# A change to a kernel

A Trainium2 kernel in Tile. Each change is traced through the code before it is run; then its result is given, and at the end why.

## The inputs

From the reference program:

~~~python
D_MODEL = 1024
BATCH = 1
SEQ = 2048
DEPTH = 1
HEAD_A = 64
N_HEADS_A = 8
C_A = N_HEADS_A * HEAD_A
R_DECAY = 64
R_ICLR = 64
R_VRES = 32
GN_EPS = HEAD_A * 1e-5
C_B = 512
CONV_W = 3
C_C = 512
POOL_WINDOWS = (2, 4, 8, 16)
N_POOL_GROUPS = 4
G_C = C_C // N_POOL_GROUPS
N_BRANCH = 3
BRANCH_W = 512
NORM_EPS = 1e-6
N_RWKV_IN = 4 * C_A + R_DECAY + R_ICLR
N_CONV_IN = 4 * C_B
N_POOL_IN = 2 * C_C
N_GATE_IN = N_BRANCH * D_MODEL
N_IN = N_RWKV_IN + N_CONV_IN + N_POOL_IN + N_GATE_IN
kernel_name = 'hybrid_rwkv7_shortconv_pool_gated_parallel'
_drawn_inputs = setup_inputs
def setup_inputs(seed: int = 0) -> dict:
    key = jax.random.key(seed)
    ks = iter(jax.random.split(key, 32))
    nrm = lambda shape, scale: scale * jax.random.normal(next(ks), shape, jnp.float32)
    uni = lambda shape, lo, hi: jax.random.uniform(next(ks), shape, jnp.float32, lo, hi)
    L = DEPTH
    Lv = DEPTH - 1
    return {
        'x': nrm((BATCH, SEQ, D_MODEL), 1.0),
        'pre_norm_w': 1.0 + nrm((L, D_MODEL), 0.1),
        'post_norm_w': 1.0 + nrm((L, D_MODEL), 0.1),
        'w_in': nrm((L, D_MODEL, N_IN), D_MODEL ** -0.5),
        'mu_shift': uni((L, N_RWKV_IN), 0.0, 1.0),
        'rwkv_w0': uni((L, C_A), -6.0, -1.0),
        'rwkv_w_up': nrm((L, R_DECAY, C_A), 0.1 * R_DECAY ** -0.5),
        'rwkv_a0': nrm((L, C_A), 0.1),
        'rwkv_a_up': nrm((L, R_ICLR, C_A), R_ICLR ** -0.5),
        'rwkv_k_k': 0.85 + nrm((L, C_A), 0.05),
        'rwkv_k_a': 1.0 + nrm((L, C_A), 0.05),
        'rwkv_r_k': nrm((L, N_HEADS_A, HEAD_A), 0.1),
        'rwkv_gn_w': 1.0 + nrm((L, C_A), 0.1),
        'rwkv_gn_b': nrm((L, C_A), 0.02),
        'vres_down': nrm((Lv, D_MODEL, R_VRES), D_MODEL ** -0.5),
        'vres_mu': uni((Lv, R_VRES), 0.0, 1.0),
        'vres_v0': nrm((Lv, C_A), 0.1),
        'vres_up': nrm((Lv, R_VRES, C_A), R_VRES ** -0.5),
        'conv_w': nrm((L, CONV_W, C_B), CONV_W ** -0.5),
        'pool_w': nrm((L, N_POOL_GROUPS, G_C, G_C), G_C ** -0.5),
        'pool_scale': 1.0 + nrm((L, C_C), 0.1),
        'w_branch': nrm((L, N_BRANCH, BRANCH_W, D_MODEL), BRANCH_W ** -0.5),
        'w_out': nrm((L, D_MODEL, D_MODEL), D_MODEL ** -0.5),
    }
def setup_inputs(seed=0):
    import zlib
    import numpy as np
    out = dict(_drawn_inputs(seed))
    spreads = {}
    factors = {'rwkv_w_up': 33.002, 'rwkv_a0': 4.165, 'rwkv_k_k': 8.262, 'rwkv_gn_b': 7.843}
    for name, (base, spread) in spreads.items():
        noise = np.random.default_rng([zlib.crc32(name.encode()), seed]).standard_normal(out[name].shape)
        drawn = base * np.exp(spread * noise) if base else spread * noise
        out[name] = __import__('jax').numpy.asarray(drawn.astype(out[name].dtype))
    for name, factor in factors.items():
        out[name] = (out[name] * factor).astype(out[name].dtype)
    return out
~~~

## The kernel

This version passes the check below. Parts that the changes do not touch are left out, as marked.

~~~python
import math
from contextlib import ExitStack
import concourse.bass as bass
import concourse.tile as tile
from concourse import mybir
from concourse.masks import make_identity
from concourse._compat import with_exitstack
F32 = mybir.dt.float32
F32R = mybir.dt.float32r
BF16 = mybir.dt.bfloat16
AF = mybir.ActivationFunctionType
ALU = mybir.AluOpType
AX = mybir.AxisListType
PSUM = bass.MemoryType.PSUM
P = 128
D = 1024
T = 2048
TH = 1024
BLK = 512
HK = 4
OPS = ("B11", "B21", "T2", "T1", "T3", "B22", "T4")
NB = TH // BLK
KT = D // P
C_A = 512
NCT = 4
# ... lines 26 to 29 left out
GN_EPS = 64 * 1e-5
# ... lines 31 to 37 left out
V_KA = 29
V_RK = 33
V_GNW = 37
V_GNB = 41
# ... lines 42 to 45 left out
def trunk_kernel(ctx, tc, x, pre_norm_w, post_norm_w, w_in, mu_shift, rwkv_w0, rwkv_w_up,
# ... lines 47 to 49 left out
    pe, act, dve, pool, sp = nc.tensor, nc.scalar, nc.vector, nc.gpsimd, nc.sync
# ... lines 51 to 56 left out
    cst = ctx.enter_context(tc.tile_pool(name="cst", bufs=1))
    hp_ = ctx.enter_context(tc.tile_pool(name="hT", bufs=7))
    wp = ctx.enter_context(tc.tile_pool(name="wp", bufs=3))
    wk = ctx.enter_context(tc.tile_pool(name="wk", bufs=6))
    xp = ctx.enter_context(tc.tile_pool(name="xp", bufs=3))
    rp = ctx.enter_context(tc.tile_pool(name="rp", bufs=1))
    ps = ctx.enter_context(tc.tile_pool(name="ps", bufs=4, space=PSUM))
    rD = tc.dram_tile([P, NCT, T], F32, name="rD")
    kD = tc.dram_tile([P, NCT, T], F32, name="kD")
    vD = tc.dram_tile([P, NCT, T], F32, name="vD")
    zD = tc.dram_tile([P, NCT, T], F32, name="zD")
    loraD = [tc.dram_tile([P, NCT, T], F32, name=f"lora{n}D") for n in range(2)]
    yD = [tc.dram_tile([P, NCT, T], F32, name=f"yD{n}") for n in range(3)]
# ... lines 70 to 72 left out
    hD = {o: tc.dram_tile([P, HK, BLK], F32, name=f"hD{o}") for o in OPS}
    wD = {o: tc.dram_tile([P, HK, BLK], F32, name=f"wD{o}") for o in OPS if o[0] == "T"}
    hR = {(0, 0): hD["B11"], (1, 0): hD["B21"], (1, 1): hD["B22"],
          (0, 1): tc.dram_tile([P, HK, BLK], F32, name="hDB12")}
    def mm_bank():
        return ps.tile([P, BLK], F32, tag="mm", name="mm")
    def rk_bank():
        return ps.tile([P, BLK], F32, tag="rk", name="rk")
    def work(name):
        return wk.tile([P, BLK + 16], F32, tag="wk", name=name)
    def bc(ap, axis, n):
        u = ap.unsqueeze(axis)
        shape = list(u.shape)
        shape[axis] = n
        return u.to_broadcast(shape)
    def half_of(h):
# ... lines 89 to 95 stand in the diff
    make_identity(nc, ident)
    mhalf = cst.tile([P, 8], F32, name="mhalf")
    pool.memset(mhalf, -0.5)
    x0 = [load_x(0, 0), load_x(4, 1)]
    prow = rp.tile([KT, P], F32, tag="sb", name="prow")
    sp.dma_start(prow, pre_norm_w[0].rearrange("(n p) -> n p", p=P))
    x0 += [load_x(1, 2), load_x(5, 3)]
    pvec = cst.tile([P, KT], F32, name="pvec")
    vec = cst.tile([P, V_N], F32, name="vec")
    def vcol(c):
        return vec[:, c:c + 1]
    def wsplit(src):
        hi = wp.tile([P, HK, P], F32R, tag="wh", name="wh")
        act.copy(hi, src)
        lo = wp.tile([P, HK, P], F32R, tag="wl", name="wl")
        pool.tensor_tensor(lo, src, hi.bitcast(F32), ALU.subtract)
        return hi, lo
    def raw_piece(src):
        w = wp.tile([P, HK, P], F32, tag="ws", name="ws", bufs=5)
        sp.dma_start(w, src)
# ... lines 116 to 122 left out
    def product(bank, wt, op, start, stop=True):
        (hi, lo), (th, tl) = wt, op
        for k in range(HK):
            pe.matmul(bank, hi[:, k, :], th[k], start=start and k == 0, stop=False, skip_group_check=True)
            pe.matmul(bank, hi[:, k, :], tl[k], start=False, stop=False, skip_group_check=True)
            pe.matmul(bank, lo[:, k, :], th[k], start=False, stop=stop and k == HK - 1, skip_group_check=True)
    sums = [pool, pool, pool, pool]
    def pair(ops, blocks, sink):
        a11, a21, a22, a12 = [raw_piece(blocks[n]) for n in (0, 2, 3, 1)]
        ba, bb = mm_bank(), mm_bank()
        product(ba, wsplit(a11), ops["B11"], True)
        p1 = work("p1")
        act.copy(p1[:, 16:], ba)
        sums[0].tensor_tensor(a11, a11, a21, ALU.subtract)
        yield
        product(bb, wsplit(a12), ops["B21"], True)
        dve.tensor_tensor(p1[:, 16:], p1[:, 16:], bb, ALU.add)
        s = wp.tile([P, HK, P], F32, tag="s", name="s", bufs=1)
# ... lines 141 to 145 left out
        act.copy(u2[:, 16:], ba)
        sums[2].tensor_tensor(a21, a21, a22, ALU.add)
        yield
        product(bb, wsplit(a21), ops["T1"], True)
        p5 = work("p5")
        act.copy(p5[:, 16:], bb)
# ... lines 152 to 154 left out
        u3 = work("u3")
        act.copy(u3[:, 16:], ba)
        dve.tensor_tensor(u3[:, 16:], u3[:, 16:], p5[:, 16:], ALU.add)
        sink(1, 1, u3[:, 16:], u3)
        yield
        product(bb, wsplit(a12), ops["B22"], False)
        dve.tensor_tensor(u2[:, 16:], u2[:, 16:], bb, ALU.add)
# ... lines 162 to 166 left out
    def single(ops, c, sink):
        a1, a2 = load_w(w_in, c)
        ba, bb = mm_bank(), mm_bank()
        product(ba, a1, ops["B11"], True)
        p1 = work("p1")
        act.copy(p1[:, 16:], ba)
        yield
        product(bb, a1, ops["T1"], True, False)
# ... lines 175 to 178 left out
        product(bb, a2, ops["B22"], False)
        dve.tensor_tensor(p1[:, 16:], p1[:, 16:], bb, ALU.add)
        second = sink(1, p1[:, 16:])
        yield
        yield from first
        yield from second
    def project(pieces, rhs_hi, rhs_lo, blocks):
        banks = [mm_bank() for _ in blocks]
        nk = 4 * len(pieces)
        for k in range(nk):
            hi, lo = pieces[k // 4]
            hi, lo = hi[:, k % 4, :], lo[:, k % 4, :]
            first, last = k == 0, k == nk - 1
            for bank, b in zip(banks, blocks):
                pe.matmul(bank, hi, rhs_hi(b, k), start=first, stop=False)
            for bank, b in zip(banks, blocks):
                pe.matmul(bank, hi, rhs_lo(b, k), start=False, stop=False)
            for bank, b in zip(banks, blocks):
                pe.matmul(bank, lo, rhs_hi(b, k), start=False, stop=last)
            if k % 2 == 1:
                yield
        return banks
    def new_op(o):
        hi = hp_.tile([P, HK, BLK], F32R, tag="hh", name=f"h{o}")
# ... lines 203 to 210 stand in the diff
        eng.tensor_tensor(op[1][k], t, op[0][k].bitcast(F32), ALU.subtract)
    def normalise(xs, dg=None):
        ss = xp.tile([P, 4], F32, tag="ss", name="ss")
        for q, xt in enumerate(xs):
            act.activation(rk_bank(), xt, AF.Square, accum_out=ss[:, q:q + 1])
        rstd(ss)
        if dg is not None:
            dve.tensor_scalar(dg, ident, ss[:, 3:4], None, ALU.mult)
            return
        for xt in xs:
            dve.tensor_scalar(xt, xt, ss[:, 3:4], None, ALU.mult)
    def transposed(xt, q, o, dg=None):
        bank = rk_bank()
        for k in range(HK):
            ks = slice(k * P, (k + 1) * P)
            if dg is None:
                pe.transpose(bank[:, ks], xt[:, ks], ident)
            else:
                pe.matmul(bank[:, ks], xt[:, ks], dg, start=True, stop=True)
        dve.tensor_tensor(o.rearrange("p (k t) -> p k t", k=HK), bank.rearrange("p (k t) -> p k t", k=HK),
                          bc(pvec[:, q * HK:(q + 1) * HK], 2, P), ALU.mult)
    LO = [pool if c == "p" else dve for c in "pdpdppddddd"]
    def first_ops(x0):
        ops = {o: (hp_.tile([P, HK, BLK], F32R, tag="hh", name=f"h{o}"),
                   hp_.tile([P, HK, BLK], F32R, tag="hl", name=f"l{o}")) for o in OPS}
        xs = dict(zip((0, 4, 1, 5), x0))
        pps = rk_bank()
        pe.transpose(pps[:, :KT], prow, ident[0:KT, 0:KT])
        dve.tensor_copy(pvec, pps[:, :KT])
        tiles, diag = {}, {}
        def fetch(j):
            for b in range(2):
                jj = j + 4 * b
                xt = xs[jj] if jj in xs else load_x(jj, 2 * j + b)
                tiles[j, b] = [xt[:, q * BLK:(q + 1) * BLK] for q in range(2)]
                dg = diag[j, b] = rp.tile([P, P], F32, tag=("sa", "sc")[b], name="dg")
                normalise(tiles[j, b], dg)
        fetch(0)
        for j in range(4):
            B = {}
            for b in range(2):
                for q in range(2):
                    t = flat(el("B"))
# ... lines 254 to 257 left out
            c0 = slice(j * P, (j + 1) * P)
            def put(o, t, eng):
                hi, lo = ops[o]
                t3 = t.rearrange("p (k t) -> p k t", k=HK)
                act.copy(hi[:, :, c0], t3)
                ins = eng.tensor_tensor(lo[:, :, c0], t3, hi[:, :, c0].bitcast(F32), ALU.subtract).ins
                if eng is pool:
                    last_lo[0] = ins
            t1, t2, t3, t4 = [flat(el("T")) for _ in range(4)]
# ... lines 267 to 270 left out
            LO[9].tensor_tensor(t2, t3, B[0, 0], ALU.add)
# ... lines 272 to 277 left out
        return {o: ([h[:, k, :] for k in range(HK)], [l[:, k, :] for k in range(HK)]) for o, (h, l) in ops.items()}
    def stage_ops(half):
        for j in range(TH // P):
            t0 = half * TH + j * P
            b, c0 = divmod(j, BLK // P)
            xs = []
            for q in range(2):
                xt = work("xt")[:, :BLK]
                sp.dma_start(xt, xT[t0:t0 + P, q * BLK:(q + 1) * BLK])
                xs.append(xt)
# ... lines 288 to 290 left out
            for q in range(2):
                t = work("hB")[:, :BLK]
                transposed(xs[q], q, t)
                sp.dma_start(hR[q, b][:, :, c0 * P:(c0 + 1) * P], t.rearrange("p (k t) -> p k t", k=HK))
            yield
        yield from stage_sums(lambda q, b, k, cs: hR[q, b][:, k, cs], hD)
    def stage_sums(block, dst):
        for k in range(2 * HK):
            k, cs = k // 2, slice(k % 2 * 256, k % 2 * 256 + 256)
            B = {}
            for q in range(2):
                t = work("hB")
                for b in range(2):
                    B[q, b] = t[:, b * 256:(b + 1) * 256]
                    sp.dma_start(B[q, b], block(q, b, k, cs))
            yield
            for o, out_, a, b in (("T1", B[0, 0], B[0, 1], B[0, 0]), ("T3", B[0, 1], B[1, 1], B[0, 1]),
                                  ("T2", B[1, 1], B[1, 1], B[0, 0]), ("T4", B[1, 0], B[1, 0], B[1, 1])):
                dve.tensor_tensor(out_, a, b, ALU.subtract)
                sp.dma_start(dst[o][:, k, cs], out_)
# ... lines 311 to 324 left out
    def prefetch_op(o, ks):
        for k in ks:
            t = early[o, k] = work("hB")[:, :BLK]
            sp.dma_start(t, hD[o][:, k, :])
    def load_op(o):
        op = new_op(o)
        for k in range(HK):
# ... lines 332 to 335 left out
    def rstd(ss):
        pool.tensor_tensor(ss[:, 2:3], ss[:, 0:1], ss[:, 1:2], ALU.add)
        pool.tensor_scalar(ss[:, 2:3], ss[:, 2:3], 1.0 / D, NORM_EPS, ALU.mult, ALU.add)
        pool.tensor_tensor(ss[:, 3:4], ss[:, 2:3], mhalf[:, 0:1], ALU.pow)
    def rwkv_cols(half, c, b, val):
        t0 = half * TH + b * BLK
        pm = work("pm")
        dve.tensor_copy(pm[:, 0:1], shc[:, c:c + 1])
        act.activation(pm[:, 1:BLK + 1], val, AF.Copy, scale=vcol(V_MU + c))
        dve.tensor_copy(shc[:, c:c + 1], pm[:, BLK:BLK + 1])
        sh = pm[:, 0:BLK]
        dve.scalar_tensor_tensor(sh, val, omu[:, c:c + 1], sh, ALU.mult, ALU.add)
        kind, i = divmod(c, NCT)
        if kind == 4:
            act.activation(sh[0:64], sh[0:64], AF.Tanh)
            return sh
        if kind == 3:
            sh = silu2(sh)
        sp.dma_start((rD, kD, vD, zD)[kind][:, i, t0:t0 + BLK], sh)
    def rwkv_pair(half, h, c):
        later = []
        def sink(e, b, val, _):
# ... lines 358 to 363 left out
        yield from in_pair(h, c * P, (c + 1) * P, sink)
    def rwkv_single(half, h, c):
        up = wp.tile([P, HK, P], F32, tag="ws", name="up", bufs=5)
        for n, w in enumerate((rwkv_w_up, rwkv_a_up)):
            sp.dma_start(up[half_of(n)], w[0].rearrange("k (i n) -> k i n", i=NCT))
        uh, ul = wsplit(up)
        def sink(b, val):
            t0 = half * TH + b * BLK
            sh = rwkv_cols(half, c, b, val)
            th, tl = [wp.tile([P, HK, P], F32R, tag=t, name=t).rearrange("p k n -> p (k n)") for t in ("wh", "wl")]
            act.copy(th, sh)
            dve.tensor_tensor(tl, sh, th.bitcast(F32), ALU.subtract)
            def products():
                for n, bias in enumerate((hw0, ha0)):
                    ns = half_of(n)
                    for i in range(NCT):
                        bank = mm_bank()
                        pe.matmul(bank, uh[ns, i, :], th[ns], start=True, stop=False)
                        pe.matmul(bank, uh[ns, i, :], tl[ns], start=False, stop=False)
                        pe.matmul(bank, ul[ns, i, :], th[ns], start=False, stop=True)
                        o = work("lo")[:, :BLK]
                        act.activation(o, bank, AF.Tanh, bias=bias[:, i:i + 1], scale=0.5)
                        sp.dma_start(loraD[n][:, i, t0:t0 + BLK], o)
                    yield
# ... lines 388 to 394 stand in the diff
        return flat(t).rearrange("p (i t) -> p i t", i=NCT)
    def ct(t):
        return flat(t).rearrange("p (a t) -> p a t", t=64)
    def c4(ap):
# ... lines 399 to 485 stand in the diff
        for q, (qs, bs_) in enumerate(quads):
            sp.dma_start(nd[q].rearrange("a s t -> s a t"), gn[qs, :, bs_])
# ... lines 488 to 513 stand in the diff
                c0 = u * 16 + g2 * 8
# ... lines 515 to 536 stand in the diff
            i_ = byv[q * 32:q * 32 + 16, :, 16:32]
            if q % 2:
                act.copy(o, i_)
            else:
                dve.tensor_copy(o, i_)
        T1 = rp.tile([P, 2 * NCT, 32], F32, tag="sc", name="T1")
# ... lines 543 to 634 stand in the diff
        dve.scalar_tensor_tensor(t, t, 1.0, val, ALU.add, ALU.mult)
        return t
    def conv_tile(half, h, i):
        def col(n):
            return OFF_CONV + n * 512 + i * P
        got, ys = {}, {}
        def conv(e, b, val, _):
            got[e, b] = val
            for b in range(NB):
                if b in ys or (0, b) not in got or (1, b) not in got or (b == 1 and 0 not in ys):
                    continue
                c, u = got[0, b], got[1, b]
                cu = work("cu")
                dve.tensor_copy(cu[:, 0:2], cvc[:, i, :])
                dve.tensor_tensor(cu[:, 2:BLK + 2], c, u, ALU.mult)
                dve.tensor_copy(cvc[:, i, :], cu[:, BLK:BLK + 2])
                act.activation(c, cu[:, 2:BLK + 2], AF.Copy, scale=qcv[:, 8 + i:9 + i])
                dve.scalar_tensor_tensor(c, cu[:, 1:BLK + 1], qcv[:, 4 + i:5 + i], c, ALU.mult, ALU.add)
                dve.scalar_tensor_tensor(c, cu[:, 0:BLK], qcv[:, i:i + 1], c, ALU.mult, ALU.add)
                ys[b] = c
        yield from in_pair(h, col(1), col(2), conv)
        done = []
        def gated(e, b, val, _):
            dve.tensor_tensor(ys[b], ys[b], silu2(val) if e else val, ALU.mult)
            done.append(b)
            if done.count(b) == 2:
                t0 = half * TH + b * BLK
                sp.dma_start(yD[1][:, i, t0:t0 + BLK], ys[b])
        yield from in_pair(h, col(0), col(3), gated)
    def pool_tile(half, h, i):
        w = WINDOWS[i]
        def sink(e, b, val, u):
            t0 = half * TH + b * BLK
            if e:
                sp.dma_start(yD[2][:, i, t0:t0 + BLK], silu2(val))
# ... lines 670 to 672 left out
            bufs = [work("win0"), work("win1")]
            step, cur, n = 1, u, 0
            while step < w:
                o = bufs[n % 2]
                x0 = 2 * step - 1
                dve.tensor_tensor(o[:, x0:], cur[:, x0:], cur[:, x0 - step:BLK + 16 - step], ALU.add)
                cur = o
                step *= 2
                n += 1
            pl = bufs[n % 2]
            o = 0
            if half == 0 and b == 0:
                cnt = xp.tile([P, 16], F32, tag="cnt", name="cnt", bufs=1)
# ... lines 686 to 688 left out
                dve.tensor_tensor(pl[:, 0:16], cur[:, 16:32], cnt, ALU.mult)
                dve.tensor_tensor(pl[:, 0:16], pl[:, 0:16], u[:, 16:32], ALU.subtract)
                o = 16
            dve.scalar_tensor_tensor(pl[:, o:BLK], cur[:, 16 + o:], 1.0 / w, u[:, 16 + o:], ALU.mult, ALU.subtract)
            sp.dma_start(pD[:, i, t0:t0 + BLK], pl[:, :BLK])
        yield from in_pair(h, OFF_POOL + i * P, OFF_POOL + 512 + i * P, sink)
    def mix_pooled(half):
        for i in range(NCT):
            pw = work("pw")[:, :P]
            sp.dma_start(pw, pool_w[i])
            pwh = wp.tile([P, P], F32R, tag="pwh", name="pwh", bufs=1)
            act.copy(pwh, pw)
            pwl = wp.tile([P, P], F32R, tag="pwl", name="pwl", bufs=1)
            pool.tensor_tensor(pwl, pw, pwh.bitcast(F32), ALU.subtract)
            for b in range(NB):
                t0 = half * TH + b * BLK
                pl = work("pl")[:, :BLK]
                sp.dma_start(pl, pD[:, i, t0:t0 + BLK])
                yield
                ph = wk.tile([P, BLK + 16], F32R, tag="wk", name="ph")[:, :BLK]
                act.copy(ph, pl)
# ... lines 710 to 717 left out
                sp.dma_start(z, yD[2][:, i, t0:t0 + BLK])
                dve.scalar_tensor_tensor(z, bk, qps[:, i:i + 1], z, ALU.mult, ALU.mult)
                sp.dma_start(yD[2][:, i, t0:t0 + BLK], z)
                yield
    def gate_pair(half, h, n, d):
        def sink(e, b, val, tile_):
            t = work("gate")[:, :BLK] if tile_ is None else val
            act.activation(t, val, AF.Tanh, scale=0.5)
            t0 = half * TH + b * BLK
            sp.dma_start(gD[n][d + e, :, t0:t0 + BLK], t)
        yield from in_pair(h, OFF_GATE + n * D + d * P, OFF_GATE + n * D + (d + 1) * P, sink)
    def load_y(half, n, b):
        op = spare_op("y") if half and (n, b) == (1, 1) else new_op(f"y{n}")
        for i in range(NCT):
            t0 = half * TH + b * BLK
# ... lines 733 to 738 left out
    def merge_tile(half, ys, d):
        acc = [None] * NB
        for n in (1, 2, 0):
            y = [ys[n, b] for b in range(NB)]
            gs = []
            for b in range(NB):
                t0 = half * TH + b * BLK
# ... lines 746 to 756 left out
        for b in range(NB):
            t0 = half * TH + b * BLK
# ... lines 759 to 772 left out
    def out_pair(ops, post, j):
# ... lines 774 to 792 left out
        def m_block(q, e):
            return mD[:, q * HK:(q + 1) * HK, (j + e) * P:(j + e + 1) * P]
        yield from pair(ops, [m_block(q, e) for e in range(2) for q in range(2)], sink)
    class Side:
        def __init__(self, gen, rate):
            self.gen, self.rate = gen, rate
            self.credit = self.pause = 0.0
            self.done = False
        def advance(self):
            self.credit += self.rate
            while self.credit >= self.pause and not self.done:
                self.credit -= self.pause
                try:
                    n = next(self.gen)
                    self.pause = 1 if n is None else n
                except StopIteration:
                    self.done = True
        def finish(self):
            for _ in self.gen:
                pass
            self.done = True
    def run(gen, *sides):
        for _ in gen:
            for side in sides:
                side.advance()
# ... lines 818 to 827 left out
    vrow = rp.tile([P, P], F32, tag="sa", name="vrow")
    pool.memset(vrow, 0.0)
    for col, n, src in ((V_MU, 17, mu_shift[0]), (V_W0, 4, rwkv_w0[0]),
# ... lines 831 to 834 left out
        sp.dma_start(vrow[col:col + n, :], src.rearrange("(n p) -> n p", p=P))
    vps = rk_bank()
    pe.transpose(vps[:, :P], vrow, ident)
    dve.tensor_copy(vec, vps[:, :V_N])
    dvec = cst.tile([P, 61], F32, name="dvec")
    used = [0]
    def derived(c, n, s1, s2):
        t = dvec[:, used[0]:used[0] + n]
        used[0] += n
        dve.tensor_scalar(t, vec[:, c:c + n], s1, s2, ALU.mult, ALU.add)
# ... lines 845 to 848 left out
    hka = derived(V_KA, 4, 0.5, 0.0)
    hkb = derived(V_KA, 4, -0.5, 1.0)
    qgw = derived(V_GNW, 4, 0.25, 0.0)
    qgb = derived(V_GNB, 4, 0.25, 0.0)
    qcv = derived(V_CONV, 12, 0.25, 0.0)
    qps = derived(V_PS, 4, 0.25, 0.0)
    qrk = derived(V_RK, 4, 0.25, 0.0)
    blockones = cst.tile([P, P], F32, name="blockones")
    pool.memset(blockones, 0.0)
    pool.memset(blockones[0:64, 0:64], 1.0)
    pool.memset(blockones[64:128, 64:128], 1.0)
    gmask = cst.tile([P, P], BF16, name="gmask")
    pool.memset(gmask, 1.0)
    for h in range(2):
        for part, base in ((0, -1), (1, 0)):
            sl = gmask[h * 64:h * 64 + 64, part * 64:part * 64 + 64]
            pool.affine_select(out=sl, in_=sl, pattern=[[1, 64]], compare_op=ALU.is_ge, fill=0.0,
                               base=base, channel_multiplier=-1)
    smask = cst.tile([P, BLK], BF16, name="smask")
    pool.memset(smask, 1.0)
    pool.memset(smask.rearrange("p (c t) -> p c t", t=64)[:, :, 0:1], 0.0)
    tinit = cst.tile([P, 8, 16], BF16, name="tinit")
    pool.memset(tinit, 0.0)
    for q in range(4):
        sl = tinit[q * 32:q * 32 + 32]
        pool.affine_select(out=sl, in_=sl, pattern=[[-1, 8], [1, 16]], compare_op=ALU.not_equal,
                           fill=1.0, base=-8 * (q % 2), channel_multiplier=0)
    shc = cst.tile([P, 17], F32, name="shc")
    pool.memset(shc, 0.0)
    cvc = cst.tile([P, NCT, 2], F32, name="cvc")
# ... lines 879 to 886 stand in the diff
    sp.dma_start(td.rearrange("q a s t -> (q a s t)").rearrange("(p f) -> p f", p=P), TT[:, 0:4].rearrange("p a t -> p (a t)"))
    h = ops
    first_proj(0, h)
# ... lines 890 to 896 stand in the diff
            run(pool_tile(half, h, i), side)
        mix = Side(mix_pooled(half), 25 / 84 if half else 25 / 62)
        if half:
            stage = Side(stage_sums(wo_block, wD), 16 / 60)
        for n in (1, 2, 0):
            for d in range(0, KT, 2):
                if half == 0 and n == 0 and d == KT - 2:
                    stage.finish()
                    prefetch_op("B11", range(2))
                run(gate_pair(half, h, n, d), side, stage, *([mix] if half else []))
        if half == 0:
            stage.finish()
            h = Lazy(OPS, load_op, 1)
            first_proj(1, h, side, mix)
            side.finish()
        mix.finish()
        stage.finish()
    for half in range(2):
        ys = Lazy([(n, b) for n in (1, 2, 0) for b in range(NB)], lambda o: load_y(half, *o), 2)
        for d in range(KT):
            run(merge_tile(half, ys, d), side)
        if half == 0:
            side.finish()
    wo = Lazy(OPS, load_wo, 1)
    sums[:] = [dve] * 4
    post = rp.tile([P, D], F32, tag="BKs", name="post")
    sp.dma_start(post, post_norm_w[0].partition_broadcast(P))
    for j in range(0, T // P, 2):
        run(out_pair(wo, post, j))
_INS = ["x", "pre_norm_w", "post_norm_w", "w_in", "mu_shift", "rwkv_w0", "rwkv_w_up", "rwkv_a0", "rwkv_a_up",
        "rwkv_k_k", "rwkv_k_a", "rwkv_r_k", "rwkv_gn_w", "rwkv_gn_b", "conv_w", "pool_w", "pool_scale",
        "w_branch", "w_out"]
def kernel(**inputs):
# ... lines 930 to 936 stand in the diff
        arrays[f"in_{name}"] = a
        args.append(nc.dram_tensor(f"in_{name}", a.shape, mybir.dt.from_np(a.dtype), kind="ExternalInput").ap())
    args.append(nc.dram_tensor("out", (1, T, D), F32, kind="ExternalOutput").ap())
    with tile.TileContext(nc) as tc:
        trunk_kernel(tc, *args)
    r = _run(nc, [arrays], core_ids=[0])
    return r.results[0]["out"]
~~~

## The check

Each version is built for the chip and then run in the instruction-level simulator with its race detector on. The run must end, and the outputs must be finite and agree with the reference within bounds. A version can fail by a data race, a semaphore race, a deadlock, NaN or inf, wrong values, a read of memory that it has not written, or a refusal by the build. The simulator fills memory that was never written with NaN and refuses most reads of bytes that still belong to an earlier tile. Tile gives a tile its slot at its first write; tiles of one tag take their slots in the order in which the code first writes them, while other ready work may be reordered; a deadlock over slots is found when the kernel is built.

## Change 1, to the kernel above

~~~diff
--- before.py
+++ after.py
@@ -89,7 +89,8 @@
         return slice(h * 64, h * 64 + 64)
     last_x, last_lo = [None], [None]
     def load_x(j, n):
-        xt = rp.tile([P, D], F32, tag=("XA", "BK", "GB", "BKs")[n % 4], name="xt")
+        tag = ("XA", "BK", "G", "BKs")[n % 4]
+        xt = rp.tile([P, D], F32, tag=tag, name="xt", bufs=2 if tag == "XA" else None)
         last_x[0] = sp.dma_start(xt, xT[j * P:(j + 1) * P, :]).ins
         return xt
     ident = cst.tile([P, P], F32, name="ident")
@@ -203,8 +204,8 @@
         lo = hp_.tile([P, HK, BLK], F32R, tag="hl", name=f"l{o}")
         return [hi[:, k, :] for k in range(HK)], [lo[:, k, :] for k in range(HK)]
     def spare_op(o):
-        hi = rp.tile([P, HK, BLK], F32R, tag="XA", name=f"h{o}")
-        lo = [rp.tile([P, 2, BLK], F32R, tag=t, name=f"l{o}") for t in ("BK", "GB")]
+        hi = rp.tile([P, HK, BLK], F32R, tag="G", name=f"h{o}")
+        lo = [rp.tile([P, 2, BLK], F32R, tag="XA", name=f"l{o}", bufs=2) for _ in range(2)]
         return [hi[:, k, :] for k in range(HK)], [lo[k // 2][:, k % 2, :] for k in range(HK)]
     def fill_op(op, k, t, eng):
         act.copy(op[0][k], t)
@@ -388,7 +389,7 @@
             return products()
         yield from single(h, c * P, sink)
     def el(name):
-        return rp.tile([P, 8, 65], F32, tag="e", name=name, bufs=10)
+        return rp.tile([P, 8, 65], F32, tag="e", name=name, bufs=12)
     def flat(t):
         return t.rearrange("p a b -> p (a b)")[:, :BLK]
     def it(t):
@@ -399,87 +400,128 @@
         return ap.rearrange("p (i c) t -> p i c t", c=2)
     def group_loads(g):
         ts = [el(n) for n in ("r", "k", "v", "sw", "ta")]
-        for n, d in ((1, kD), (3, loraD[0]), (4, loraD[1]), (2, vD), (0, rD)):
+        for n, d in ((1, kD), (3, loraD[0]), (4, loraD[1]), (0, rD), (2, vD)):
             sp.dma_start(it(ts[n]), d[:, :, g * P:(g + 1) * P])
         return ts
-    def group_keys(ts):
-        k, kk, sq = ts[1], el("kk"), el("sq")
+    def both(f):
+        for h in range(2):
+            f(h, half_of(h))
+    def quarters(bank, src):
+        for a in range(2 * NCT):
+            both(lambda h, hs: pe.matmul(bank[hs, a * 64:a * 64 + 64], src[hs, a], ident[hs, hs], start=True, stop=True))
+    def group_head(g):
+        r, k, v, sw, ta = group_loads(g)
+        yield
+        yield
+        yield
+        kk, sq = el("kk"), el("sq")
         dve.tensor_tensor(it(kk), it(k), bc(vec[:, V_KK:V_KK + 4], 2, P), ALU.mult)
         act.activation(flat(sq), flat(kk), AF.Square)
-        return ts + [kk, sq]
-    def rwkv_groups(gs):
-        head = group_loads(gs[0])
-        yield 1
-        head = group_keys(head)
-        yield 1.5
-        for g in gs:
-            head = yield from rwkv_group(g, head, g + 1 if g + 1 in gs else None)
-    def rwkv_group(g, head, following):
-        t0 = g * P
-        r, k, v, sw, ta, kk, sq = head
+        act.activation(flat(sw), flat(sw), AF.Identity, bias=one)
+        yield
+        yield
+        f = el("f")
+        for i in range(NCT):
+            act.activation(it(f)[:, i], it(ta)[:, i], AF.Identity, bias=hkb[:, i:i + 1], scale=hka[:, i:i + 1])
         bs = rk_bank()
-        for i in range(NCT):
-            pe.matmul(bs[:, 2 * i:2 * i + 2], it(sq)[:, i], blockones[:, 0:P:64], start=True, stop=True)
-        bv = rk_bank()
-        for i in range(NCT):
-            pe.transpose(bv[:, i * P:(i + 1) * P], it(v)[:, i], ident)
-        bvv = bv.rearrange("p (i h v) -> p h i v", i=NCT, h=2)
-        dve.tensor_scalar(flat(sw), flat(sw), 1.0, None, ALU.add)
+        for a in range(2 * NCT):
+            both(lambda h, hs: pe.matmul(bs[hs, a:a + 1], ct(sq)[hs, a], blockones[hs, h * 64:h * 64 + 1],
+                                         start=True, stop=True))
         S = el("S")
         dve.tensor_tensor_scan(flat(S), smask, flat(sw), 0.0, ALU.mult, ALU.add)
-        m = rp.tile([P, 3, 8], F32, tag="gst", name="gst")
-        rs = m[:, 2]
-        rc = rs.rearrange("p (i c) -> p i c", c=2)
-        bsv = bs[:, :8].rearrange("p (i h) -> p i h", h=2)
-        for c in range(2):
-            for h in range(2):
-                dve.tensor_scalar(rc[half_of(h), :, c], bsv[half_of(c), :, h], 1e-24, None, ALU.max)
+        rs = rp.tile([P, 8], F32, tag="rs", name="rs", bufs=2)
+        dve.tensor_scalar(rs, bs[:, :8], 1e-24, None, ALU.max)
         dve.reciprocal(rs, rs)
+        yield
         EG, EN = el("EG"), el("EN")
         pool.memset(EG[:, :, 0:1], 1.0)
         act.activation(EG[:, :, 1:65], ct(S), AF.Exp, scale=-0.5 * DECAY)
         act.activation(ct(EN), ct(S), AF.Exp, scale=0.5 * DECAY)
+        dve.scalar_tensor_tensor(flat(ta), flat(ta), 1.0, flat(kk), ALU.add, ALU.mult)
+        yield
+        dve.tensor_tensor(flat(f), flat(f), flat(k), ALU.mult)
+        yield
+        BK = rp.tile([P, 2, 2 * NCT, 64], F32, tag="BK", name="BK")
+        dve.scalar_tensor_tensor(BK[:, 0], ct(ta), 0.5, ct(EN), ALU.mult, ALU.mult)
+        dve.tensor_tensor(BK[:, 1], ct(f), ct(EN), ALU.mult)
+        yield
+        XA = rp.tile([P, 2 * NCT, 2, 64], F32, tag="XA", name="XA", bufs=2)
+        dve.scalar_tensor_tensor(XA[:, :, 0], ct(kk), -1.0, EG[:, :, 0:64], ALU.mult, ALU.mult)
+        yield
+        dve.tensor_tensor(XA[:, :, 1], ct(r), EG[:, :, 1:65], ALU.mult)
+        dve.tensor_tensor(flat(r), flat(r), flat(f), ALU.mult)
+        return r, v, EG, rs, BK, XA
+    def group_tail(g, by, v):
+        t0 = g * P
+        m = rp.tile([P, 3, 8], F32, tag="gst", name="gst")
+        yv = by.rearrange("p (a v) -> p a v", v=64)
+        dve.tensor_reduce(m[:, 0], yv, AX.X, ALU.add)
+        dve.tensor_scalar(m[:, 0], m[:, 0], -1.0 / 64, None, ALU.mult)
+        yield
+        d, q = el("d"), el("q")
+        dve.tensor_tensor(ct(d), yv, bc(m[:, 0], 2, 64), ALU.add)
+        act.activation(flat(q), flat(d), AF.Square)
+        yield
+        yield
+        dve.tensor_reduce(m[:, 1], ct(q), AX.X, ALU.add)
+        dve.tensor_scalar(m[:, 1], m[:, 1], 1.0 / 64, GN_EPS, ALU.mult, ALU.add)
+        pool.tensor_tensor(m[:, 2], m[:, 1], mhalf, ALU.pow)
+        z = el("z")
+        sp.dma_start(it(z), zD[:, :, t0:t0 + P])
+        yield
+        yield
+        dve.tensor_tensor(ct(d), ct(d), bc(m[:, 2], 2, 64), ALU.mult)
+        yield
+        yield
+        bt = rk_bank()
+        quarters(bt, ct(d))
+        y = d
+        for i in range(NCT):
+            act.activation(it(y)[:, i], bt[:, i * P:(i + 1) * P], AF.Identity,
+                           bias=qgb[:, i:i + 1], scale=qgw[:, i:i + 1])
+        yield
+        dve.tensor_tensor(flat(y), flat(y), flat(v), ALU.add)
+        pool.tensor_tensor(flat(y), flat(y), flat(z), ALU.mult)
+        yield
+        sp.dma_start(yD[0][:, :, t0:t0 + P], it(y))
+    def rwkv_groups(gs):
+        head = yield from group_head(gs[0])
+        yield
+        tail = iter(())
+        for g in gs:
+            head, tail = yield from rwkv_group(g, head, tail, g + 1 if g + 1 in gs else None)
+        yield from tail
+    def rwkv_group(g, head, before, following):
+        r, v, EG, rs, BK, XA = head
+        after, got = [None], [None]
+        def step(n=1, begin=False):
+            if begin and following is not None:
+                after[0] = group_head(following)
+            for _ in range(n):
+                next(before, None)
+                if after[0] is not None:
+                    try:
+                        next(after[0])
+                    except StopIteration as e:
+                        after[0], got[0] = None, e.value
+                yield
+        G = rp.tile([P, 2, 2, 2 * NCT, 64], F32, tag="G", name="G")
+        vt = rp.tile([P, 2 * NCT, 64], F32, tag="vt", name="vt")
+        bv = rk_bank()
+        quarters(bv, ct(v))
+        act.copy(vt, bv.rearrange("p (a v) -> p a v", v=64))
         for c in range(2):
-            for h in range(2):
-                for kind in range(2):
-                    act.copy(stk[c][kind][half_of(1 - h), h], bvv[half_of(c), h])
-        yield 0.5
-        f = el("f")
-        for i in range(NCT):
-            dve.tensor_scalar(it(f)[:, i], it(ta)[:, i], hka[:, i:i + 1], hkb[:, i:i + 1], ALU.mult, ALU.add)
-        dve.tensor_tensor(flat(f), flat(f), flat(k), ALU.mult)
-        BK = rp.tile([P, 2 * NCT, P], F32, tag="BK", name="BK")
-        for h in range(2):
-            hs = half_of(h)
-            dve.tensor_tensor(BK[hs, :, half_of(1 - h)], ct(f)[hs], ct(EN)[hs], ALU.mult)
-        dve.scalar_tensor_tensor(flat(ta), flat(ta), 1.0, flat(kk), ALU.add, ALU.mult)
-        for h in range(2):
-            hs = half_of(h)
-            dve.scalar_tensor_tensor(BK[hs, :, hs], ct(ta)[hs], 0.5, ct(EN)[hs], ALU.mult, ALU.mult)
-        XA = rp.tile([P, 2, NCT, 2, P], F32, tag="XA", name="XA")
-        for h in range(2):
-            hs = half_of(h)
-            dve.scalar_tensor_tensor(XA[hs, h, :, :, 0:64], c4(ct(kk))[hs], -1.0, c4(EG[:, :, 0:64])[hs],
-                                     ALU.mult, ALU.mult)
-            dve.tensor_tensor(XA[hs, h, :, :, 64:128], c4(ct(r))[hs], c4(EG[:, :, 1:65])[hs], ALU.mult)
-        for i in range(NCT):
-            dve.scalar_tensor_tensor(it(r)[:, i], it(r)[:, i], qrk[:, i:i + 1], it(f)[:, i], ALU.mult, ALU.mult)
-        yield 3.5
-        GB = rp.tile([P, 2, NCT, 2, 64], F32, tag="GB", name="GB")
-        for c in range(2):
-            for h in range(2):
-                hs, os_ = half_of(h), half_of(1 - h)
-                bg = rk_bank()
+            bgs = [rk_bank() for _ in range(2)]
+            for n in range(2):
                 for i in range(NCT):
-                    pe.matmul(bg[:, i * P:(i + 1) * P], BK[hs, 2 * i + c, :],
-                              XA[hs, h, i, c, :], start=True, stop=True)
-                g3 = bg.rearrange("p (i t) -> p i t", i=NCT)
-                g4, m3 = [t.rearrange("p (x t) -> p x t", t=64) for t in (bg, gmask)]
-                dve.tensor_tensor(GB[hs, :, :, c, :], g4[hs].rearrange("p (i x) t -> p x i t", x=2), bc(m3[hs], 2, NCT),
-                                  ALU.mult)
-                dve.tensor_tensor(XA[os_, h, :, c, :], g3[os_], bc(gmask[os_, :], 1, NCT), ALU.mult)
-            yield 1.5
-        gn = GB[:, 0].rearrange("p i c t -> p (i c) t")
+                    both(lambda h, hs: pe.matmul(bgs[n][hs, i * P:(i + 1) * P], BK[hs, n, 2 * i + c],
+                                                 XA[hs, 2 * i + c].rearrange("p x t -> p (x t)"), start=True, stop=True))
+            for n in range(2):
+                dve.tensor_tensor(G[:, n].rearrange("p x (i c) t -> p c x i t", c=2)[:, c],
+                                  bgs[n].rearrange("p (i x t) -> p x i t", x=2, t=64),
+                                  bc(gmask.rearrange("p (x t) -> p x t", t=64), 2, NCT), ALU.mult)
+            yield from step()
+        gn = G[:, 0, 0]
         dve.tensor_tensor(gn, gn, bc(rs, 2, 64), ALU.mult)
         quads = [(slice(q * 32, q * 32 + 32), slice(q % 2 * 32, q % 2 * 32 + 32)) for q in range(4)]
         nd = tc.dram_tile([4, 2 * NCT, 32, 32], F32, name=f"nd{g}")
@@ -488,26 +530,30 @@
         BKs = rp.tile([P, 2, 2 * NCT, 64], F32, tag="BKs", name="BKs")
         for n in range(2):
             bt = rk_bank()
-            for a in range(NCT):
-                pe.transpose(bt[:, a * P:a * P + P], BK[:, n * NCT + a, :], ident)
-            act.copy(BKs[:, :, n * NCT:(n + 1) * NCT], bt.rearrange("p (a h k) -> p h a k", a=NCT, h=2))
-            yield 0.5
-        bb = rk_bank()
-        pe.matmul(bb, blockones, flat(r), start=True, stop=True)
-        dve.tensor_tensor(flat(v), bb, flat(v), ALU.mult)
-        ndf = nd.rearrange("q a s t -> (q a) s t")
-        NBt = rp.tile([P, 16, 16], F32, tag="BK", name="NB")
-        for u in range(2):
-            us = slice(u * 16, u * 16 + 16)
-            for g2 in range(2):
-                sp.dma_start(NBt[(2 * u + g2) * 32:(2 * u + g2) * 32 + 32], ndf[:, us, us])
+            quarters(bt, BK[:, n])
+            act.copy(BKs[:, n], bt.rearrange("p (a k) -> p a k", k=64))
+            if n:
+                ndf = nd.rearrange("q a s t -> (q a) s t")
+                NBt = rp.tile([P, 16, 16], F32, tag="NB", name="NB")
+                for u in range(2):
+                    us = slice(u * 16, u * 16 + 16)
+                    for g2 in range(2):
+                        sp.dma_start(NBt[(2 * u + g2) * 32:(2 * u + g2) * 32 + 32], ndf[:, us, us])
+                bb = rk_bank()
+                for i in range(NCT):
+                    pe.matmul(bb[:, i * P:(i + 1) * P], qones[:, i], it(r)[:, i], start=True, stop=True)
+                dve.tensor_tensor(flat(v), bb, flat(v), ALU.mult)
+            yield from step()
         Tt = rp.tile([P, 8, 16], F32, tag="sa", name="Tt")
         tmp = rp.tile([P, 8, 16], F32, tag="sb", name="Ttmp")
         act.copy(Tt, tinit)
+        yield from step(2)
         for j in range(15):
             n = 15 - j
             dve.tensor_tensor(tmp[:, :, :n], bc(NBt[:, j, j + 1:], 1, 8), bc(Tt[:, :, j], 2, n), ALU.mult)
             dve.tensor_tensor(Tt[:, :, j + 1:], Tt[:, :, j + 1:], tmp[:, :, :n], ALU.add)
+            if j in (3, 7, 11):
+                yield from step()
         tdf = td.rearrange("q a s t -> (q a) s t")
         for u in range(2):
             for g2 in range(2):
@@ -515,22 +561,23 @@
                 sp.dma_start(tdf[:, c0:c0 + 8, u * 16:u * 16 + 16], Tt[(2 * u + g2) * 32:(2 * u + g2) * 32 + 32])
         for q, (qs, bs_) in enumerate(quads):
             sp.dma_start(TT[qs, :, bs_], td[q].rearrange("a s t -> s a t"))
-        yield 8.5
-        Td = rp.tile([P, 2 * NCT, 64], F32, tag="BK", name="Td")
+        yield from step(3, True)
+        Td = rp.tile([P, 2 * NCT, 64], F32, tag="Td", name="Td")
         dve.transpose(Td.rearrange("p a t -> p (a t)"), TT.rearrange("p a t -> p (a t)"))
+        yield from step()
         bx = rk_bank()
         bxv = bx[:, :256].rearrange("p (a t) -> p a t", a=8)
         byv = bx[:, 256:].rearrange("p (a t) -> p a t", a=8)
-        for q, (qs, bs_) in enumerate(quads):
-            for a in range(2 * NCT):
+        for a in range(2 * NCT):
+            for q, (qs, bs_) in enumerate(quads):
                 ks = slice(q * 32, q * 32 + 16)
                 pe.matmul(bxv[qs, a], gn[ks, a, bs_], Td[ks, a, bs_], start=True, stop=True,
                           tile_position=(q * 32, q * 32))
         X = rp.tile([P, 2 * NCT, 32], F32, tag="sb", name="X")
         act.copy(X, bxv)
-        yield 1.0
-        for q, (qs, bs_) in enumerate(quads):
-            for a in range(2 * NCT):
+        yield from step()
+        for a in range(2 * NCT):
+            for q, (qs, bs_) in enumerate(quads):
                 pe.matmul(byv[qs, a], X[qs, a], TT[qs, a, bs_], start=True, stop=True, tile_position=(q * 32, q * 32))
         for q, (qs, bs_) in enumerate(quads):
             o = TT[q * 32:q * 32 + 16, :, q % 2 * 32 + 16:q % 2 * 32 + 32]
@@ -543,92 +590,72 @@
         for h in range(2):
             s0 = slice(h * 64, h * 64 + 32)
             dve.transpose(T1[s0].rearrange("p a t -> p (a t)"), TT[s0, :, 0:32])
-        yield 1
+        yield from step()
         b1 = rk_bank()
         b1v = b1[:, :256].rearrange("p (a t) -> p a t", a=8)
         b2v = b1[:, 256:].rearrange("p (a t) -> p a t", a=8)
         M1 = rp.tile([P, 2 * NCT, 32], F32, tag="sb", name="M1")
         lowr = [(slice(h * 64, h * 64 + 32), slice(h * 64 + 32, h * 64 + 64)) for h in range(2)]
-        for h, (s0, s1) in enumerate(lowr):
-            for a in range(2 * NCT):
+        for a in range(2 * NCT):
+            for h, (s0, s1) in enumerate(lowr):
                 pe.matmul(b1v[s1, a], gn[s0, a, 32:64], T1[s0, a], start=True, stop=True,
                           tile_position=(h * 64, h * 64 + 32))
+        for h, (s0, s1) in enumerate(lowr):
             act.copy(M1[s1], b1v[s1])
-        yield 1.0
-        for h, (s0, s1) in enumerate(lowr):
-            for a in range(2 * NCT):
+        yield from step()
+        for a in range(2 * NCT):
+            for h, (s0, s1) in enumerate(lowr):
                 pe.matmul(b2v[s0, a], M1[s1, a], TT[s1, a, 32:64], start=True, stop=True,
                           tile_position=(h * 64 + 32, h * 64))
+        for h, (s0, s1) in enumerate(lowr):
             act.copy(TT[s0, :, 32:64], b2v[s0])
-        head = group_loads(following) if following else None
-        by = [rk_bank()[:, :256].rearrange("p (i v) -> p i v", i=NCT) for _ in range(2)]
-        ec = c4(EG)[:, :, :, 64]
+        yield from step()
+        by = rk_bank()
         for c in range(2):
-            SV, UV = stk[c]
-            SN = stk[1 - c][0]
+            SV, SN = state[c], state[1 - c]
             br = rk_bank()
             r3 = br[:, :256].rearrange("p (i v) -> p i v", i=NCT)
             u3 = br[:, 256:].rearrange("p (i v) -> p i v", i=NCT)
             for i in range(NCT):
-                for h in range(2):
-                    pe.matmul(r3[half_of(h), i], XA[:, h, i, c, 0:64], SV[:, h, i], start=True, stop=True)
+                a = 2 * i + c
+                both(lambda h, hs: pe.matmul(r3[hs, i], G[hs, 1, 0, a], vt[hs, a], start=True, stop=False,
+                                             skip_group_check=True))
+                both(lambda h, hs: pe.matmul(r3[hs, i], XA[hs, a, 0], SV[hs, i], start=False, stop=True,
+                                             skip_group_check=True))
             R = rp.tile([P, NCT, 64], F32, tag="sa", name="R")
             act.copy(R, r3)
-            yield 1
+            yield from step()
             for i in range(NCT):
-                for h in range(2):
-                    hs = half_of(h)
-                    pe.matmul(u3[hs, i], TT[hs, 2 * i + c], R[hs, i], start=True, stop=True)
-            for h in range(2):
-                hs = half_of(h)
-                dve.tensor_tensor(UV[hs, h], u3[hs], bc(rc[hs, :, c], 2, 64), ALU.mult)
-            yield 1
+                both(lambda h, hs: pe.matmul(u3[hs, i], TT[hs, 2 * i + c], R[hs, i], start=True, stop=True))
+            U = rp.tile([P, NCT, 64], F32, tag="sc", name="U")
+            dve.tensor_tensor(U, u3, bc(rs.rearrange("p (i c) -> p i c", c=2)[:, :, c], 2, 64), ALU.mult)
+            yield from step()
             bS = rk_bank()
             s3 = bS[:, :256].rearrange("p (i v) -> p i v", i=NCT)
             for i in range(NCT):
-                for h in range(2):
-                    pe.matmul(s3[half_of(h), i], BKs[:, h, 2 * i + c], UV[:, h, i], start=True, stop=True)
-            tS = rp.tile([P, NCT, 64], F32, tag="sc", name="tS")
-            for h in range(2):
-                hs = half_of(h)
-                dve.tensor_tensor(tS[hs], s3[hs], SV[hs, h], ALU.add)
-                dve.tensor_tensor(SN[hs, h], tS[hs], bc(ec[hs, :, c], 2, 64), ALU.mult)
-            yield 0.5
+                a = 2 * i + c
+                both(lambda h, hs: pe.matmul(s3[hs, i], BKs[hs, 1, a], vt[hs, a], start=True, stop=False,
+                                             skip_group_check=True))
+                both(lambda h, hs: pe.matmul(s3[hs, i], BKs[hs, 0, a], U[hs, i], start=False, stop=True,
+                                             skip_group_check=True))
+            dve.tensor_tensor(SN, s3, SV, ALU.add)
+            dve.tensor_tensor(SN, SN, bc(c4(EG)[:, :, c, 64], 2, 64), ALU.mult)
             for i in range(NCT):
-                for h in range(2):
-                    hs, y = half_of(h), by[h][half_of(c), i]
-                    pe.matmul(y, XA[:, h, i, c, 64:128], SV[:, h, i], start=True, stop=False)
-                    pe.matmul(y, GB[hs, 1, i, c], UV[hs, h, i], start=False, stop=True)
-        m2 = m[:, 0].rearrange("p (i h) -> p h i", h=2)
-        for h in range(2):
-            dve.tensor_reduce(m2[:, h], by[h], AX.X, ALU.add)
-        dve.tensor_scalar(m[:, 0], m[:, 0], -1.0 / 64, None, ALU.mult)
-        d, q = el("d"), el("q")
-        d4 = flat(d).rearrange("p (i h v) -> p h i v", i=NCT, h=2)
-        for h in range(2):
-            dve.tensor_tensor(d4[:, h], by[h], bc(m2[:, h], 2, 64), ALU.add)
-        act.activation(flat(q), flat(d), AF.Square)
-        dve.tensor_reduce(m[:, 1], ct(q), AX.X, ALU.add)
-        dve.tensor_scalar(m[:, 1], m[:, 1], 1.0 / 64, GN_EPS, ALU.mult, ALU.add)
-        pool.tensor_tensor(m[:, 2], m[:, 1], mhalf, ALU.pow)
-        dve.tensor_tensor(ct(d), ct(d), bc(m[:, 2], 2, 64), ALU.mult)
-        if following:
-            head = group_keys(head)
-        z = el("z")
-        sp.dma_start(it(z), zD[:, :, t0:t0 + P])
-        yield 4
-        bt = rk_bank()
-        for i in range(NCT):
-            pe.transpose(bt[:, i * P:(i + 1) * P], it(d)[:, i], ident)
-        y = d
-        for i in range(NCT):
-            act.activation(it(y)[:, i], bt[:, i * P:(i + 1) * P], AF.Identity,
-                           bias=qgb[:, i:i + 1], scale=qgw[:, i:i + 1])
-        dve.tensor_tensor(flat(y), flat(y), flat(v), ALU.add)
-        pool.tensor_tensor(flat(y), flat(y), flat(z), ALU.mult)
-        sp.dma_start(yD[0][:, :, t0:t0 + P], it(y))
-        yield 1
-        return head
+                a = 2 * i + c
+                ys = slice(a * 64, a * 64 + 64)
+                both(lambda h, hs: pe.matmul(by[hs, ys], G[hs, 1, 1, a], vt[hs, a], start=True, stop=False,
+                                             skip_group_check=True))
+                both(lambda h, hs: pe.matmul(by[hs, ys], XA[hs, a, 1], SV[hs, i], start=False, stop=False,
+                                             skip_group_check=True))
+                both(lambda h, hs: pe.matmul(by[hs, ys], G[hs, 0, 1, a], U[hs, i], start=False, stop=True,
+                                             skip_group_check=True))
+            yield from step()
+        for _ in before:
+            yield
+        if after[0] is not None:
+            got[0] = yield from after[0]
+            yield
+        return got[0], group_tail(g, by, v)
     def silu2(val):
         t = work("silu")[:, :BLK]
         act.activation(t, val, AF.Tanh, scale=0.5)
@@ -879,8 +906,13 @@
     pool.memset(cvc, 0.0)
     plc = cst.tile([P, NCT, 16], F32, name="plc")
     pool.memset(plc, 0.0)
-    stk = [[cst.tile([P, 2, NCT, 64], F32, name=f"stk{c}{k}") for k in range(2)] for c in range(2)]
-    pool.memset(stk[0][0], 0.0)
+    state = [cst.tile([P, NCT, 64], F32, name=f"state{c}") for c in range(2)]
+    pool.memset(state[0], 0.0)
+    qones = cst.tile([P, NCT, P], F32, name="qones")
+    for i in range(NCT):
+        dve.tensor_scalar(qones[:, i], blockones, qrk[:, i:i + 1], None, ALU.mult)
+    one = cst.tile([P, 1], F32, name="one")
+    pool.memset(one, 1.0)
     TT = cst.tile([P, 2 * NCT, 64], F32, name="TT")
     pool.memset(TT, 0.0)
     td = tc.dram_tile([4, 2 * NCT, 32, 32], F32, name="td")
@@ -890,7 +922,7 @@
     stage = Side(stage_ops(1), 41 / 58)
     for half in range(2):
         atoms = 168 + (60 if half == 0 else 8 * 6 - 12)
-        side = Side(rwkv_groups(range(half * 8, half * 8 + 8)), 8 * 29.812 / (atoms * 1.03))
+        side = Side(rwkv_groups(range(half * 8, half * 8 + 8)), 8 * 32.4 / (atoms * 1.03))
         for i in range(NCT):
             run(conv_tile(half, h, i), side)
         for i in range(NCT):
@@ -930,7 +962,7 @@
     import numpy as _np
     import concourse.bacc as _bacc
     from concourse.bass_utils import run_bass_kernel_spmd as _run
-    nc = _bacc.Bacc("TRN2", target_bir_lowering=False, num_devices=1)
+    nc = _bacc.Bacc("TRN2", target_bir_lowering=False, num_devices=1, dynamic_dma_scratch_size=1024)
     arrays, args = {}, []
     for name in _INS:
         a = _np.ascontiguousarray(inputs[name])
~~~

### Trace

1. The diff in order.
- `load_x`: tags XA (two bufs), BK, G, BKs.
- `spare_op`: hi moves to G, both lo tiles to XA.
- `el`: tag "e" goes from 10 to 12 bufs.
- The group code is split into `group_head`, `rwkv_group` and `group_tail`, driven by `step`. New tags are G, vt, NB, Td and rs. BK becomes [P,2,8,64] and XA [P,8,2,64] with two bufs.
- `stk` is replaced by `state[0..1]`, plus `qones` and `one`.
- PE loops are interleaved over quadrants, and `by` becomes one full bank that lives into the next group.
- The side rate changes, and `dynamic_dma_scratch_size=1024` is added.

2. Space per partition. GB 4 KiB becomes G 8 KiB (+4). XA goes from 1×8 to 2×4 (0). BK and BKs stay at 4. vt +2, Td +2, NB +1, rs small, el +2×2080 B. In cst, `stk` gives back 4×2 KiB, while `state` takes 2×1 and `qones` 2. Net growth is about 9 KiB. The Trainium skill's SBUF page counts a 16 KiB descriptor scratch out of the 224 KiB; the argument 1024 reads as cutting that by about 15 KiB. Every printed DMA is issued from `sp`, so no printed descriptor ring needs it. The full total cannot be formed, but the balance moves the right way.

3. Tags outside the groups. `load_x` runs n=0..7, giving XA, BK, G, BKs, XA and so on; each xt is 4 KiB and fits. `spare_op` is taken in `load_y` only with `half` and (1,1), and `side.finish()` at the end of merge half 0 precedes it. Hi is 4×512×4 = 8 KiB, the size of G. The two lo tiles live together, and XA has two slots. Every printed request for XA says two bufs.

4. Can the "e" slots deadlock? Steps of one group before `step(3, True)`: c=0,1 give 1–2, n=0,1 give 3–4, `step(2)` 5–6, j=3,7,11 give 7–9. The tail has nine yields: call 1 takes m0, call 2 d and q, call 4 z, call 6 scales, call 8 transposes, call 9 adds, call 10 issues the store. Call 10 falls in the first trip of `step(3, True)`, where `next(before, None)` stands ahead of `next(after[0])`. So d, q, z and the older v have had all their uses written before the next head's first load.

5. Counting on. At head start v(g) and EG(g) are live; r(g) was last read by `bb`. Five loads make 7; kk, sq make 9; f and S make 11. sq goes after `bs` and sw after the scan; EG and EN then make 11 again. With v(g-1), d, q, z early in a group: r, v, EG of g plus four is 7. The peak is at most 12, so no first write waits on a use that stands later in the code.

6. Single-buffer tiles. BK(g+1) is written on head call 9, long after `quarters(bt, BK[:, n])` of group g. XA(g+1) is written on calls 10–11 while XA(g) is still read in the c loop; two bufs cover it. rs(g+1) on call 6 coexists with rs(g): two bufs. G and vt are written only at the next group's start, after the last `by` matmul. The head finishes on call 11 of the 14 left. U and T1 share "sc", R and Tt "sa": lives are disjoint.

7. PSUM slots. `rk` has four banks. `by(g)` is read by tail calls 1 and 2, after `bv`, two `bgs` and two more `bgs`. At most by plus two bgs are live, with `bv` already copied. In the c loop `by`, `br`, `bS` make three; head's `bs` falls on call 6, before `by` is first written. `bx` and `b1` are each held across one step; the other users are done with theirs inside one atom. No cycle.

8. Accumulation bits. The skill's PSUM page says a start clears the bank's bits on the quadrants written. Does `by[hs, ys]` lose sums? For each a: start for h=0 (quadrants 0–1), start for h=1 (2–3), then the adds, all closed before the next a starts. A later start clears bits, not data, and no finished a is added to again; c=1 likewise. `r3` and `s3` close each i in the same way, and `u3` starts after `r3` is copied.

9. Do row tiles collide in a bank? Every `both` pairs rows hs with output hs, hence different quadrants. `bxv` and `byv` use (q*32, q*32). `b1v` goes to quadrants 1 and 3, `b2v` to 0 and 2 after M1 is copied from b1. No bank × quadrant takes two row tiles with nothing between them.

10. Values. `bgs[n][hs]` = BK[hs,n,a]ᵀ·XA[hs,a], giving [s,(x t)]. The G view `p c x i t` at c is [P,2,4,64]; the mask unsqueezed at 2 matches. gn = G[:,0,0] is [s,a,t], as before. `r3` sums G[1,0]·vt and XA[0]·S; the state sums BKs[1]·vt and BKs[0]·U, then adds S and scales by EG's last column; y sums three terms. Those are the old stacked products taken apart. rs[hs,a] comes from `bs[hs, a:a+1]`, summed over head h's 64 channels, so it sits on head-major time rows as U needs.

11. Order of overwrites. `f` reads ta on call 6, and ta is overwritten on call 7. XA[1] reads r before r becomes r·f. `v` is transposed to vt before `flat(v)` is scaled. SN overwrites state[1-c], while the y matmuls read SV=state[c]. `qones` carries qrk by contraction row, replacing the old multiply on r.

12. Tail layout. `quarters(bt, ct(d))` turns [t,v] at hs into [v,t] at column a*64, which is i*128+c*64+t, the `it` layout for `qgw`/`qgb`. All 512 columns of `by` are written, since a=2i+c covers 0..7.

13. Names and operands. `one`, `qones` and `state[0]` are written before `rwkv_groups` first runs. Each DVE instruction has at most one PSUM tensor; Pool touches SBUF only. EG column 0 gets its memset. Generators end cleanly: the last group has `following` None, and `yield from tail` drains the last tail.

14. Weighing. The riskiest new access is the overlapped head against the twelve "e" slots and the held `by` bank. The tail ending on call 10, ahead of the head's first load, closes the slots; the reads on calls 1–2 close the bank. What remains is the unseen space total and the smaller scratch. The forecast is a pass.

Verdict before the run: it passes the check (chance of passing: 85 in 100).

### Result

The version passed the check.

## Why change 1 passed

A near version was refused by the build:

~~~text
AssertionError: In a pool, same tags must have the same bufs, align_bytes and offset, but bufs 2 != 1 or align_bytes 32 != 32 or offset None != None for XA
  line 843, in run: side.advance()
  line 832, in advance: n = next(self.gen)
  line 487, in rwkv_groups: head = yield from group_head(gs[0])
  line 447, in group_head: XA = rp.tile([P, 2 * NCT, 2, 64], F32, tag="XA", name="XA", bufs=2)
~~~

From that version to this one:

~~~diff
--- before.py
+++ after.py
@@ -90,5 +90,6 @@
     last_x, last_lo = [None], [None]
     def load_x(j, n):
-        xt = rp.tile([P, D], F32, tag=("XA", "BK", "G", "BKs")[n % 4], name="xt")
+        tag = ("XA", "BK", "G", "BKs")[n % 4]
+        xt = rp.tile([P, D], F32, tag=tag, name="xt", bufs=2 if tag == "XA" else None)
         last_x[0] = sp.dma_start(xt, xT[j * P:(j + 1) * P, :]).ins
         return xt
@@ -205,5 +206,5 @@
     def spare_op(o):
         hi = rp.tile([P, HK, BLK], F32R, tag="G", name=f"h{o}")
-        lo = [rp.tile([P, 2, BLK], F32R, tag=t, name=f"l{o}") for t in ("BK", "XA")]
+        lo = [rp.tile([P, 2, BLK], F32R, tag="XA", name=f"l{o}", bufs=2) for _ in range(2)]
         return [hi[:, k, :] for k in range(HK)], [lo[k // 2][:, k % 2, :] for k in range(HK)]
     def fill_op(op, k, t, eng):
@@ -408,5 +409,5 @@
     def quarters(bank, src):
         for a in range(2 * NCT):
-            both(lambda h, hs: pe.transpose(bank[hs, a * 64:a * 64 + 64], src[hs, a], ident[hs, hs]))
+            both(lambda h, hs: pe.matmul(bank[hs, a * 64:a * 64 + 64], src[hs, a], ident[hs, hs], start=True, stop=True))
     def group_head(g):
         r, k, v, sw, ta = group_loads(g)
~~~

The change gives tag `XA` a second slot in `group_head`: `XA = rp.tile([P, 2 * NCT, 2, 64], F32, tag="XA", name="XA", bufs=2)`, because the next group's XA is written while the current group's c loop still reads its own. Pool `rp` is opened with `bufs=1`, so every other request for that tag must also say two.

Two other places use it. `load_x` now passes `bufs=2 if tag == "XA" else None`, and `spare_op` asks for both lo tiles with `tag="XA"` and `bufs=2`.

The near version left `load_x` without a count, so the tag was first made with the pool's 1. The builder stopped at the `group_head` request: "same tags must have the same bufs ... bufs 2 != 1 ... for XA". That rule comes from the message. The run shows only this first conflict; the near version's `spare_op`, which also named `XA` without a count, was never reached, so its own refusal is not run.

With equal counts the sizes also fit: xt is 1024×4 = 4 KiB, each lo tile 2×512×4 = 4 KiB, XA 8×2×64×4 = 4 KiB.

On a chip. No chip run of this version is shown, and a pass in the simulator leaves that open.

The trace in hindsight. The forecast was right. Step 3 decided the near version's risk: "Every printed request for XA says two bufs". Steps 4 to 7 closed the overlap over slots and banks.

Step 2 says "Every printed DMA is issued from `sp`". The printed `sp.dma_start` calls bear this out, and "Net growth is about 9 KiB" recounts: G 4, vt 2, Td 2, NB 1, el 4160 B (about 4.1) and rs 64 B, less 8 − 2 − 2 = 4 in cst, give about 9.1, so it stands.

Step 2 rested on left-out allocations and a guess at the scratch argument; the pass settles that the build found space.

To carry over. When a change gives one tile of a shared tag its own `bufs`, check every other request for that tag in the pool, including helpers outside the edited loop, for the same count.
